# A change to a kernel

A Trainium2 kernel in raw Bass. Each change is traced through the code before it is run; then its result is given, and at the end why.

## The inputs

From the reference program:

~~~python
D_MODEL = 1024
BATCH = 1
SEQ = 2048
DEPTH = 1
N_GROUPS = 5
HEAD_DIM = 64
GROUP_HEADS = 4
GROUP_W = GROUP_HEADS * HEAD_DIM
MIX_W = N_GROUPS * GROUP_W
N_MEM = 256
CHUNK = 128
CONV_K = 4
RWKV_DECAY_RANK = 16
RWKV_A_RANK = 16
EPS = 1e-6
A_COLS = (GROUP_W, GROUP_W, GROUP_W)
B_COLS = (GROUP_W, GROUP_W, GROUP_W, GROUP_HEADS, GROUP_W)
C_COLS = (2 * GROUP_W, GROUP_W, GROUP_HEADS, GROUP_HEADS, GROUP_W, GROUP_W)
D_COLS = (GROUP_W, RWKV_DECAY_RANK, GROUP_W, GROUP_W, RWKV_A_RANK, GROUP_W)
M_COLS = (GROUP_W, GROUP_W)
GROUP_COLS = (sum(A_COLS), sum(B_COLS), sum(C_COLS), sum(D_COLS), sum(M_COLS))
D_W = sum(D_COLS)
IN_COLS = sum(GROUP_COLS)
CTX_LEN = 256
GRID_W = 64
F_WIDTH = D_MODEL // 2
F_GROUPS = 4
F_GROUP_DIM = F_WIDTH // F_GROUPS
NA_WIDTH = D_MODEL - F_WIDTH
NA_HEADS = NA_WIDTH // HEAD_DIM
MIX_WIDTH = F_WIDTH + NA_WIDTH
IN_COLS_2 = 2 * F_WIDTH + 4 * NA_WIDTH
WIN_ROWS_MAX = 8
WIN_COLS = 16
NEG_INF = -1e30
_drawn_inputs = setup_inputs
def setup_inputs(seed=0):
    out = dict(first_inputs(seed))
    for name, value in second_inputs(seed + 1).items():
        if name != "x":
            out[name + "_2"] = value
    return out
def setup_inputs(seed=0):
    import zlib
    import numpy as np
    out = dict(_drawn_inputs(seed))
    spreads = {}
    factors = {'sgu_norm_g': 8.0,
     'sgu_b': 3.372,
     'fox_q_g': 8.0,
     'fox_k_g': 7.627,
     'mlstm_conv_b': 8.0,
     'mlstm_i_b': 200.0,
     'rwkv_w2': 6.821,
     'rwkv_a0': 6.398,
     'rwkv_k_k': 200.0,
     'rwkv_k_a': 2.72,
     'mem_norm_g': 8.0,
     'mem_q_g': 8.0,
     'mem_k_g': 8.0,
     'norm_g_2': 7.07,
     'b_ada_2': 3.529,
     'q_norm_g_2': 8.0,
     'k_norm_g_2': 8.0,
     'rel_bias_2': 47.178}
    for name, (base, spread) in spreads.items():
        noise = np.random.default_rng([zlib.crc32(name.encode()), seed]).standard_normal(out[name].shape)
        drawn = base * np.exp(spread * noise) if base else spread * noise
        out[name] = jnp.asarray(drawn.astype(out[name].dtype))
    for name, factor in factors.items():
        out[name] = (out[name] * factor).astype(out[name].dtype)
    return out
~~~

## The kernel

This version passes the check below. Parts that the changes do not touch are left out, as marked.

~~~python
from contextlib import ExitStack
import numpy as np
import concourse.bass as bass
from concourse import mybir
F32 = mybir.dt.float32
F32R = mybir.dt.float32r
U32 = mybir.dt.uint32
ALU = mybir.AluOpType
ACT = mybir.ActivationFunctionType
AX = mybir.AxisListType
P = 128
T = 2048
NT = T // P
# ... lines 14 to 21 left out
BANK = 512
PASSES = ((0, 0), (0, 1), (1, 0))
class Early:
    def __init__(self, nc, name):
        self.nc, self.name, self.ctx = nc, name, ExitStack()
    def sb(self, name, shape, dt=F32, side="left"):
        return self.ctx.enter_context(self.nc.sbuf_tensor(f"{self.name}_{name}", shape, dt, side=side))
    def ps(self, name, shape, dt=F32):
        return self.ctx.enter_context(self.nc.psum_tensor(f"{self.name}_psum_{name}", shape, dt))
class Phase:
    def __init__(self, nc, name):
        self.nc, self.name, self.ctx, self.memory, self.sems = nc, name, ExitStack(), ExitStack(), []
    def sb(self, name, shape, dt=F32, side="left"):
        return self.memory.enter_context(self.nc.sbuf_tensor(f"{self.name}_{name}", shape, dt, side=side))
    def ps(self, name, shape, dt=F32):
        return self.memory.enter_context(self.nc.psum_tensor(f"{self.name}_psum_{name}", shape, dt))
    def sem(self, name):
        s = self.ctx.enter_context(self.nc.semaphore(f"{self.name}_{name}"))
        self.sems.append(s)
        return s
# ... lines 42 to 54 left out
def along(column, n):
    return column.unsqueeze(2).to_broadcast([column.shape[0], column.shape[1], n])
# ... lines 57 to 82 left out
        sem = self.ph.sem
# ... lines 84 to 110 left out
def tile_pass_1(nc, d, g, begun):
    ph, xt, staging, x_in, w_in = begun.ph, begun.xt, begun.staging, begun.x_in, begun.w_in
    norm_gain, norm_in, STAGES = begun.norm_gain, begun.norm_in, begun.STAGES
    sb, sem = ph.sb, ph.sem
# ... lines 115 to 128 left out
        sb(n, [P, width], side="right") for n, width in (
            ("uv", 2 * GW), ("uv_2", 2 * GW), ("qkm", NQ * HD), ("qkm_2", NQ * HD), ("v_out", GW), ("c_out", 2 * GW),
            ("vn", GW), ("v2", GW), ("mixed", GW), ("y_out", GW), ("qkm2", NQ * HD)))
# ... lines 132 to 160 left out
    with nc.Block() as block:
        @block.sync
        def _(sp):
# ... lines 164 to 184 left out
            bias = bias_rows(sp, d, bias_copied)
# ... lines 186 to 194 left out
            for i in range(NT):
# ... lines 196 to 212 left out
                if i < LAST:
                    for _ in range(BIAS_ROWS):
                        rows_copied = next(bias, rows_copied)
# ... lines 216 to 257 left out
        def _(act):
            def square_x(i):
# ... lines 260 to 262 left out
                nc.scalar.activation(junk[:], xt[:], ACT.Square, scale=DM ** -0.5, accum_out=x_sq[:]).then_inc(x_sq_ready, 1)
# ... lines 264 to 321 left out
        def _(dve):
# ... lines 323 to 330 left out
            def v_norms(i):
# ... lines 332 to 337 left out
                nc.vector.tensor_tensor(heads(v2[:]), heads(v), along(v_rstd[:], HD), ALU.mult)
                dve.drain()
                nc.vector.tensor_tensor(vn[:], v2[:], sgu_gain[:], ALU.mult).then_inc(vn_ready, 1)
            def q_norms(i):
# ... lines 342 to 347 left out
                nc.vector.tensor_tensor(heads(qkm2[:]), heads(qkm[i % 2]), along(q_rstd[:], HD), ALU.mult)
                dve.drain()
                nc.vector.tensor_tensor(qkm[i % 2], qkm2[:], qk_gain[:], ALU.mult).then_inc(qkn_ready, 1)
            def y_outputs(i):
                dve.wait_ge(mix_ready, i + 1)
                nc.vector.tensor_tensor(heads(mixed[:]), heads(p_mix[:, 0:GW]), along(sgu_b[:], HD), ALU.add)
# ... lines 354 to 573 left out
        sb, sem = ph.sb, ph.sem
# ... lines 575 to 611 left out
        at = self.PRODUCTS[i][1] * self.HK
# ... lines 613 to 663 left out
class Gates:
    R, C = 2 * GH, NT
    def __init__(self, ph, nc, d):
        sb, sem = ph.sb, ph.sem
        self.nc, self.d = nc, d
        self.logit, self.i_gate, self.e, self.f_sum, self.a, self.run_max, self.w_inter, self.w_new, self.e_neg_m, self.before = (
            sb(n, [P, P]) for n in ("g_logit", "g_i", "g_e", "g_f_sum", "g_a", "g_run_max", "g_w_inter", "g_w_new", "g_e_neg_m",
                                    "g_before"))
        self.ones, self.fox = sb("g_ones", [P, P]), [sb(f"g_fox{n}", [P, P], F32R) for n in range(2)]
        self.bias, self.i_bias, self.off, self.prev, self.neg_end, self.carry = (
# ... lines 674 to 694 left out
    def load_consts(self, sp):
        sp.dma_start(self.bias[:], self.d["f_bias"]).then_inc(self.const_in, 16)
# ... lines 697 to 718 left out
    def log_sigmoid(self, act):
        act.wait_ge(self.abs_ready, 1)
        self.nc.scalar.activation(self.e[:], self.e[:], ACT.Exp)
        act.drain()
        self.nc.scalar.activation(self.e[:], self.e[:], ACT.Ln, bias=1.0).then_inc(self.ln_ready, 1)
    def exponentials(self, act):
        nc = self.nc
        act.wait_ge(self.args_ready, 1)
        nc.scalar.activation(self.w_inter[:], self.run_max[:], ACT.Exp, scale=-1.0, bias=self.prev[:])
        nc.scalar.activation(self.w_new[:], self.a[:], ACT.Exp, bias=self.neg_end[:])
        nc.scalar.activation(self.e_neg_m[:], self.e_neg_m[:], ACT.Exp, scale=-1.0)
        nc.scalar.activation(self.carry[:], self.carry[:], ACT.Exp)
# ... lines 731 to 741 left out
    def first_part(self, dve):
# ... lines 743 to 745 left out
        nc.vector.tensor_scalar(self.logit[:], self.logit[:], self.bias[:], None, ALU.add)
# ... lines 747 to 784 left out
    sb, sem = ph.sb, ph.sem
# ... lines 786 to 958 left out
class Plan:
    def __init__(self, nh, blocks_of, units_of, lag=None, parts=1):
        self.parts = parts
        self.steps, self.units, self.ends, self.unit_ends = [], [], [], []
        self.nh, self.before = nh, []
# ... lines 964 to 986 left out
        due.sort(key=lambda turn: turn[0:2])
        self.items = [(n, m) for _, _, n, m in due]
        self.before = [[] for _ in range(len(self.steps) + 4)]
        for i, turn in enumerate(due):
            self.before[turn[0]].append(i)
# ... lines 992 to 1000 left out
def interleave(*programs):
    turns = [[next(p, None), p] for p in programs]
    while turns := [t for t in turns if t[0] is not None]:
        turn = min(turns, key=lambda t: t[0])
        turn[0] = next(turn[1], None)
# ... lines 1006 to 1022 left out
def attention(nc, d, g, ph, plan, kT, v, loads, load_head, query_rows, key_rows, key_tops, y_dst, tri=None, key_bias=None, tables=None, fills=(), late_fills=(),
              s_bufs=3, m_bufs=2, o_bufs=2, m_banks=1, sums=None, inverses=None, begun=None, next_pass=None):
    sb, ps, sem = ph.sb, ph.ps, ph.sem
# ... lines 1026 to 1095 left out
    def on_gpsimd(pool):
# ... lines 1097 to 1121 left out
        for n in range(n_groups):
# ... lines 1123 to 1128 left out
            nc.gpsimd.tensor_tensor(diag[n % 2][:], g.ident[:].unsqueeze(1).to_broadcast([P, GROUP, P]),
                                    along(neg[:, n * GROUP:(n + 1) * GROUP], P), ALU.mult).then_inc(diag_ready, 1)
    def on_tensor(pe):
# ... lines 1132 to 1143 left out
        def unit(i):
            h, q, u, pieces, masked = plan.units[plan.items[i][1]]
            await_loads(tops_in, 0, h)
            out = p_m[i % m_bufs]
            await_taken(i - m_bufs)
            for at, k, n in pieces:
                last = nc.tensor.matmul(out[:, at:at + n], query_rows(h % 2, q1[h % 2])[:, u * P:(u + 1) * P],
                                        key_rows(h % 2)[:, k:k + n], start=True, stop=not masked)
            if masked:
                last = nc.tensor.matmul(out[:, at + n - P:at + n], ident[:], tri_q[:], start=False, stop=True)
            last.then_inc(unit_ready, 1)
# ... lines 1155 to 1162 left out
        def scores(s):
            h, q, b, lo, hi, first, _ = plan.steps[s]
            n, cols, out = plan.group(h, q), slice(q * BANK + lo, q * BANK + hi), p_s[s % s_bufs]
# ... lines 1166 to 1179 left out
            nc.tensor.matmul(out[:, lo:hi], kT[h % 2][:, at], q1[h % 2][:, cols], start=True, stop=False)
            if tri and b >= q * GROUP:
                nc.tensor.matmul(out[:, lo:lo + P], ident[:], tri_k[:], start=False, stop=False)
            if key_tops:
                nc.tensor.matmul(out[:, lo:hi], key_tops(h % 2)[:, at], q2[h % 2][:, cols], start=False, stop=True)\
                    .then_inc(s_ready, 1)
            else:
                nc.tensor.matmul(out[:, lo:hi], kT[h % 2][:, at], q2[h % 2][:, cols], start=False, stop=False)
# ... lines 1188 to 1201 left out
        if key_bias:
            key_bias.turn(pe, p_o[0])
        if not tables:
            pe.wait_ge(const_ready, 1)
        for s in range(n_steps + 2):
            yield s
            for i in plan.before[s] if s < len(plan.before) else ():
                if plan.items[i][1] is None:
                    spread(i)
                else:
                    unit(i)
# ... lines 1213 to 1216 left out
    def on_scalar(act):
# ... lines 1218 to 1231 left out
        for s in range(n_steps + 4):
# ... lines 1233 to 1242 left out
            if local_before[s + 1] > local_before[s]:
                act.wait_ge(biased, local_before[s + 1])
                nc.scalar.activation(out, out, ACT.Exp).then_inc(prob_ready, 1)
            else:
# ... lines 1247 to 1249 left out
                nc.scalar.activation(out, p_s[s % s_bufs][:, lo:hi], ACT.Exp,
                                     bias=key_bias.column(h, b) if key_bias else 0.0).then_inc(prob_ready, 1)
# ... lines 1252 to 1308 left out
class KeyBias:
    def __init__(self, ph, g, nc):
        self.nc, self.g = nc, g
        self.rows, self.cols = ph.sb("a_rows", [GH * NT, P]), ph.sb("a_cols", [P, GH * NT])
# ... lines 1313 to 1315 left out
    def turn(self, pe, bank):
        pe.wait_ge(self.rows_in, 16)
        n = GH * NT
        self.nc.tensor.transpose(bank[:, 0:n], self.rows[:], self.g.ident[0:n, 0:n]).then_inc(self.turned, 1)
        pe.wait_ge(self.ready, 1)
    def keep(self, dve, bank):
        dve.wait_ge(self.turned, 1)
        self.nc.vector.tensor_copy(self.cols[:], bank[:, 0:GH * NT]).then_inc(self.ready, 1)
    def column(self, h, b):
        return self.cols[:, h * NT + b:h * NT + b + 1]
# ... lines 1326 to 1329 left out
        sb, sem = self.ph.sb, self.ph.sem
# ... lines 1331 to 1417 left out
GRID_W = 64
# ... lines 1419 to 1434 left out
def side_inputs(nc, d, g):
    ph = Phase(nc, "side")
    sb, ps, sem = ph.sb, ph.ps, ph.sem
# ... lines 1438 to 1460 left out
        sem(n) for n in ("x_sq_ready", "x_rstd_ready", "xs_ready", "xT_ready", "slot_ready"))
    k_ready, v_ready, v_out_ready, k_sq_ready, k_rstd_ready, kn_ready, kT_ready, kT_out_ready = (
        sem(n) for n in ("k_ready", "v_ready", "v_out_ready", "k_sq_ready", "k_rstd_ready", "kn_ready", "kT_ready", "kT_out_ready"))
    v_stored, kT_stored = ([sem(f"{n}{b}") for b in range(2)] for n in ("v_stored", "kT_stored"))
    with nc.Block() as block:
# ... lines 1466 to 1545 left out
        def _(act):
            def square(i):
# ... lines 1548 to 1551 left out
                nc.scalar.activation(xs[i % 2][:], src.xt[:, j, :], ACT.Square, scale=DM ** -0.5, accum_out=x_sq[i][:])\
                    .then_inc(x_sq_ready, 1)
            def fill(i):
# ... lines 1555 to 1562 left out
                scale = mem_scale if src is mem else g.scale_c
                for k in range(KB):
                    nc.scalar.activation(x_slot[i % 2][:, k * P:(k + 1) * P], p_xT[:, k, :], ACT.Identity, scale=scale[:, k:k + 1],
                                         bias=0.0 if src is mem else g.shift_c[:, k:k + 1])
# ... lines 1567 to 1600 left out
        def _(dve):
# ... lines 1602 to 1607 left out
            def dot(n, of, out):
                dve.wait_ge(ada_in[n % ADA_BUFS], 16 * (n // ADA_BUFS + 1))
                dve.drain()
                nc.vector.tensor_tensor_reduce(junk[:], ada_w[n % ADA_BUFS][:], cond[:, of, :], 1.0, 0.0, ALU.mult, ALU.add, out)\
# ... lines 1612 to 1618 left out
            def scales(i, scale, shift):
# ... lines 1620 to 1623 left out
                return nc.vector.scalar_tensor_tensor(scale[:], mod[:, KB:2 * KB, i], 1.0, g_cols[:], ALU.add, ALU.mult)
# ... lines 1625 to 1634 left out
            def k_scaled(i):
                W, gain = tiles[i][0].W, tiles[i][0].gain
                dve.wait_ge(k_rstd_ready, i + 1)
                nc.vector.tensor_tensor(heads(k2[:, 0:W]), heads(kn[i % 2][:, 0:W]), along(k_rstd[:, 0:W // HD], HD), ALU.mult)
# ... lines 1639 to 1726 left out
def bias_rows(sp, d, copied):
    low, high = WIN_C // 2, GRID_W - WIN_C // 2 + 1
    def of_query(q):
        mid, full = d["rel_mid"][:, :, GRID_W - 1 - q:2 * GRID_W - 1 - q], d["rel_bias"]
        if low <= q < high:
            return [(0, GRID_W, mid)]
        if q < low:
            return [(0, WIN_C, full[:, :, WIN_C - 1 - q:2 * WIN_C - 1 - q]), (WIN_C, GRID_W, mid[:, :, WIN_C:])]
        first = GRID_W - WIN_C
        return [(0, first, mid[:, :, 0:first]), (first, GRID_W, full[:, :, first - q + WIN_C - 1:first - q + 2 * WIN_C - 1])]
    def of_key(k):
        mid, full = d["rel_mid_rev"][:, :, GRID_W - 1 - k:2 * GRID_W - 1 - k], d["rel_bias_rev"]
        if k < WIN_C:
            return [(0, low, full[:, :, WIN_C - 1 - k:WIN_C - 1 - k + low]), (low, GRID_W, mid[:, :, low:])]
        if k < GRID_W - WIN_C:
            return [(0, GRID_W, mid)]
        return [(0, high, mid[:, :, 0:high]), (high, GRID_W, full[:, :, high - k + WIN_C - 1:GRID_W - k + WIN_C - 1])]
# ... lines 1744 to 1754 left out
        sb, sem = self.early.sb, self.ph.sem
# ... lines 1756 to 1769 left out
def tile_pass_2(nc, d, g, begun):
    ph, early, MB, BUFFERS = begun.ph, begun.early, begun.MB, begun.BUFFERS
    staging, y, yT, z, yz_in, w_in = begun.staging, begun.y, begun.yT, begun.z, begun.yz_in, begun.w_in
    sb, sem = ph.sb, ph.sem
# ... lines 1774 to 1794 left out
        sem(n) for n in ("yT_ready", "o_ready", "x_sq_ready", "x_rstd_ready", "xs_ready", "xT_ready", "x_filled", "combined_ready",
                         "taken"))
# ... lines 1797 to 1822 left out
    with nc.Block() as block:
# ... lines 1824 to 1948 left out
        def _(act):
# ... lines 1950 to 1952 left out
            def fill(j, b):
# ... lines 1954 to 1956 left out
                for k in range(KB):
                    nc.scalar.activation(slot[b][:, k, :], p_x[:, k, :], ACT.Identity, scale=g.scale_x[:, k:k + 1],
                                         bias=g.shift_x[:, k:k + 1])
                act.drain().then_inc(x_filled, 1)
            def tile(j, b, first, last, second=False):
# ... lines 1962 to 1965 left out
                nc.scalar.activation(xs[:], x[b][:], ACT.Square, scale=DM ** -0.5, accum_out=x_sq[:]).then_inc(x_sq_ready, 1)
# ... lines 1967 to 2069 left out
def feature_pass_2(nc, d, g, ph, fp, of_fourier):
    sb, ps, sem = ph.sb, ph.ps, ph.sem
# ... lines 2072 to 2093 left out
    SETS = [1 if n % 2 else 2 if of == "qk" and n % 4 else 0 for n, (_, _, of) in enumerate(items)]
# ... lines 2095 to 2103 left out
    with nc.Block() as block:
        @block.sync
        def _(sp):
            def store(n):
                half, j, of = items[n]
                columns = slice(half * HT, (half + 1) * HT)
                for b in (1, 0):
                    done = stored[SETS[n]][b]
                    if of == "qk":
# ... lines 2113 to 2117 left out
                    elif of == "v":
# ... lines 2119 to 2122 left out
                    elif of == "in":
# ... lines 2124 to 2202 left out
        def _(act):
# ... lines 2204 to 2222 left out
            def roots(n):
                for b in (1, 0):
                    act.wait_ge(spread_in[b], 16 * (among(n, "qk") + 1))
                    nc.scalar.activation(spread[b][:], spread[b][:], ACT.Sqrt, scale=1.0 / HD, bias=g.eps[:]).then_inc(roots_ready[b], 1)
# ... lines 2227 to 2246 left out
        def _(dve):
            def norm(n, b):
# ... lines 2249 to 2294 left out
            for n in range(LAST + 1):
# ... lines 2296 to 2307 left out
                norm(n - 1, 1)
                norm(n - 1, 0)
# ... lines 2310 to 2325 left out
def fourier(nc, d, g, at_start):
    ph, ch, w4, const_in = at_start.ph, at_start.ch, at_start.w4, at_start.const_in
    sb, ps, sem = ph.sb, ph.ps, ph.sem
# ... lines 2329 to 2346 left out
    turns_raw, turns, scale = sb("turns_raw", [1, P]), sb("turns", [1, P], F32R), sb("scale", [P, 2], F32R)
# ... lines 2348 to 2366 left out
    with nc.Block() as block:
# ... lines 2368 to 2406 left out
        def _(pool):
            nc.gpsimd.memset(u[:, :, T:T + 1], 0.0)
            pool.drain().then_inc(padded, 1)
            nc.gpsimd.memset(raw(scale[:]), (T * P) ** -0.5)
# ... lines 2411 to 2427 left out
        def _(pe):
# ... lines 2429 to 2453 left out
            for i, (parity, b) in enumerate(GROUPS_OUT):
# ... lines 2455 to 2475 left out
                if i == 1:
                    pe.wait_ge(z_low, 4 * NQ_T)
                    for part in range(2):
                        for a in range(NQ_T):
                            nc.tensor.matmul(p_b[7][0:2, :], scale[:], z_parts[part][:, 0, a, :], start=(part == 0 and a == 0), stop=False)
                    for part in range(2):
                        last = nc.tensor.matmul(p_b[7][0:2, :], scale[0:1, :], row_parts[:, part, :], start=False, stop=(part == 1))
# ... lines 2483 to 2608 left out
        sb, sem = self.ph.sb, self.ph.sem
# ... lines 2610 to 2625 left out
        at = slice(part * HD, (part + 1) * HD)
# ... lines 2627 to 2699 left out
        sb, sem = self.ph.sb, self.ph.sem
# ... lines 2701 to 2763 left out
        at = slice(b * HD, (b + 1) * HD)
# ... lines 2765 to 2772 left out
def final_pass(nc, d, g, out_weights, begun):
    ph, y, yT, z, x1, inv, yz_in, x1_in = (begun.ph, begun.y, begun.yT, begun.z, begun.x1, begun.inv, begun.yz_in, begun.x1_in)
    sb, ps, sem = ph.sb, ph.ps, ph.sem
# ... lines 2776 to 2789 left out
    with nc.Block() as block:
# ... lines 2791 to 2817 left out
        def _(pe):
            def turn(j, b, order):
                pe.wait_ge(yz_in[b], 80 * (j + 1))
                for k in range(KB // 2):
                    rows = y[b][:, k * P:(k + 1) * P]
                    if order is g.ident:
                        last = nc.tensor.transpose(p_t[b][:, k, :], rows, order[:])
                    else:
                        last = nc.tensor.matmul(p_t[b][:, k, :], rows, order[:], start=True, stop=True)
                last.then_inc(t_ready[b], 1)
# ... lines 2828 to 2843 left out
            def pair(j, order, order_next, first=False):
                turn(j, 1, order)
                project(j, 0, first)
                turn(j + 1, 0, order_next)
                project(j, 1)
            FIRST_FLIPPED = PAIRS // 2
            turn(0, 0, g.ident)
# ... lines 2851 to 2857 left out
            turn(PAIRS - 1, 1, flip)
# ... lines 2859 to 2924 left out
F_B, F_KK, F_R, F_V, F_RK, F_K = range(6)
NF = 6
NB = GW // P
RANK = 16
DECAY = float(np.exp(-0.5))
CELL = 32
# ... lines 2931 to 2934 left out
class Cells:
# ... lines 2936 to 2940 left out
    def place(self, ph):
        self.low, self.x = (ph.sb(n, [P, N_CELLS // P, CELL, CELL]) for n in ("cells_low", "cells_x"))
        self.less = ph.sb("cells_less", [P, N_CELLS // P, CELL * CELL // 4])
        self.stored, self.low_in, self.x_stored = (ph.sem(f"cells_{n}") for n in ("stored", "low_in", "x_stored"))
        self.x_done = [ph.sem(f"cells_x{a}_done") for a in range(N_CELLS // P)]
    def eliminate(self, queue, engine, a):
# ... lines 2947 to 2953 left out
        for j in range(CELL - 1):
            yield self.FIRST + j / self.STEPS
            shape = [P, CELL - 1 - j, j + 1]
            less = self.less[:, a, 0:(CELL - 1 - j) * (j + 1)].rearrange("p (i k) -> p i k", k=j + 1)
            below = x[:, j + 1:, 0:j + 1]
            queue.drain()
            engine.tensor_tensor(less, low[:, j + 1:, j:j + 1].to_broadcast(shape),
                                 x[:, j:j + 1, 0:j + 1].to_broadcast(shape), ALU.mult)
            queue.drain()
            last = engine.tensor_tensor(below, below, less, ALU.subtract)
# ... lines 2964 to 2967 left out
        for part, at in enumerate(self.STORED_AT):
# ... lines 2969 to 2991 left out
def mlstm(nc, d, g, first, factors):
    sb, ps, sem = first.ph.sb, first.ph.ps, first.ph.sem
    VW = HD + 1
    NB = GW // P
    TURN, LEAD, AFTER = 10, 8, 1
    qk = [first.qk, sb("qk1", [P, 2 * NB, P])]
# ... lines 2998 to 3004 left out
    cols = sb("cols", [P, 4 * GH])
    kw = sb("kw", [P, GW])
    arg, e, sm = sb("arg", [P, GH, P]), sb("e", [P, GH, P]), sb("sm", [P, GH, P])
    state = sb("state", [P, NB, 2 * VW])
# ... lines 3009 to 3015 left out
    p_sums = p_t[:, 0:NB * NT * 2]
# ... lines 3017 to 3019 left out
    names = ("pe_done", "o_used", "pad_ready", "t_ready", "cols_ready", "st_ready", "max_ready", "arg_ready", "e_ready",
             "mask_ready", "sm_ready", "kw_ready", "num_ready", "inter_ready", "state_out", "state_ready", "nd_done",
             "gate_in", "gate_ready", "gate_free", "h_sq_ready", "h_rstd_ready", "h_in", "m_ready", "m_stored", "inter_kept")
    (pe_done, o_used, pad_ready, t_ready, cols_ready, st_ready, max_ready, arg_ready, e_ready, mask_ready, sm_ready,
# ... lines 3024 to 3076 left out
    def on_scalar(act):
# ... lines 3078 to 3080 left out
        nc.scalar.activation(carry[:], p_max[:, :, 0:NT], ACT.Copy, scale=-1.0).then_inc(carry_ready, 1)
        for c in range(NT):
# ... lines 3083 to 3087 left out
            for half in range(2):
                at = slice(half * HD, (half + 1) * HD)
                nc.scalar.activation(k_pad[at, half::2, :], qk[b][at, NB:2 * NB, :], ACT.Copy)
# ... lines 3091 to 3094 left out
            nc.scalar.activation(gate[:], o_in[b][:], ACT.Exp, scale=-1.0).then_inc(gate_in, 1)
            act.drain().then_inc(o_used, 1)
            act.wait_ge(arg_ready, c + 1)
            nc.scalar.activation(e[:], arg[:], ACT.Exp).then_inc(e_ready, 1)
    def on_tensor(pe):
# ... lines 3100 to 3105 left out
        for c in range(NT):
# ... lines 3107 to 3112 left out
            for n in range(NB):
                nc.tensor.transpose(p_t[:, n * P:(n + 1) * P], qk[b][:, NB + n, :], g.ident[:])
# ... lines 3115 to 3121 left out
            pe.wait_ge(arg_ready, c + 1)
            pe.wait_ge(state_ready, c + 1)
            for n in range(NB):
# ... lines 3125 to 3134 left out
            for n in range(NB):
# ... lines 3136 to 3147 left out
        for n in range(NB):
# ... lines 3149 to 3151 left out
            factors.sum_squares(pe, n, p_sums)
    def on_vector(dve):
# ... lines 3154 to 3157 left out
        for c in range(NT):
            yield TURN * c + 1 - LEAD
            dve.wait_ge(t_ready, c + 1)
            nc.vector.tensor_copy(cols[:], p_t[:, GW:GW + 4 * GH])
            dve.drain()
            a, w_inter, w_new, e_neg_m = (cols[:, n * GH:(n + 1) * GH] for n in range(4))
            nc.vector.scalar_tensor_tensor(heads(kw[:]), heads(p_t[:, 0:GW]), HD ** -0.5, along(w_new, HD),
# ... lines 3165 to 3168 left out
            dve.drain().then_inc(arg_ready, 1)
            yield TURN * c + 3 - LEAD
            dve.wait_ge(inter_ready, c + 1)
            nc.vector.tensor_tensor(nd[:], p_inter[:, 0:GH * VW].rearrange("p (h d) -> p h d", d=VW), along(w_inter, VW),
# ... lines 3173 to 3175 left out
            for n in range(NB):
# ... lines 3177 to 3199 left out
            nc.vector.tensor_tensor(heads(h_tmp[:]), nd2[:, :, 0:HD], along(inv[:], HD), ALU.mult)
# ... lines 3201 to 3210 left out
            nc.vector.tensor_tensor(heads(h_tmp[:]), heads(h1[:]), along(h_rstd[:], HD), ALU.mult)
# ... lines 3212 to 3216 left out
        factors.keep_sums(dve, p_sums)
    return on_sync, on_gpsimd, on_tensor, on_scalar, on_vector
class Factors:
    STACK, SECOND = 3 * RANK, 64
    LOW = SECOND + STACK
    def __init__(self, ph, nc, d):
        self.nc, self.d, self.ph = nc, d, ph
        self.mu, self.cols, self.head_sel = (
            ph.sb(n, shape, side="right") for n, shape in (("mu", [self.LOW, 1]), ("cols", [P, NB, 5]), ("head_sel", [P, 2])))
        self.norm_sq, self.norm = (ph.sb(n, [P, NB, NT, 2], side="right") for n in ("norm_sq", "norm"))
        self.up, self.up_parts = ph.sb("up", [self.LOW, GW], side="right"), ph.sb("up_parts", [self.LOW, GW], F32R, side="right")
        self.ahead = ExitStack()
        def right(name, dt=F32):
            return self.ahead.enter_context(nc.sbuf_tensor(f"cells_{name}", [P, T], dt, side="right"))
# ... lines 3231 to 3237 left out
        self.k_in = [ph.sem(f"k{n}_in") for n in range(NB)]
# ... lines 3239 to 3244 left out
    def place(self):
        self.ahead.close()
        self.big = self.ph.sb("big", [P, NF, NB, T], side="right")
        self.to_next = self.ph.sb("to_next", [P, NB, NT], side="right")
# ... lines 3249 to 3257 left out
    def keep_sums(self, dve, sums):
        dve.wait_ge(self.sums_ready, NB)
        self.nc.vector.tensor_scalar(self.norm_sq[:].rearrange("p n c h -> p (n c h)"), sums, 1e-24, None, ALU.max)\
            .then_inc(self.clamped, 1)
    def preparation(self, first):
# ... lines 3263 to 3265 left out
        def on_sync(sp):
# ... lines 3267 to 3272 left out
            sp.dma_start(self.up[:], d["rwkv_up"]).then_inc(self.const_in, 16)
            sp.dma_start(self.cols[:], d["rwkv_cols"]).then_inc(self.cols_in, 16)
            yield first + 4
            for n in range(NB):
                sp.dma_start(self.k[n][:], d["rwkv_T"][GW + n * P:GW + (n + 1) * P, :]).then_inc(self.k_in[n], 16)
        def on_gpsimd(pool):
# ... lines 3279 to 3289 left out
            nc.gpsimd.tensor_copy(self.up_parts[:], self.up[:])
            pool.drain()
            for at in self.blocks((2,)):
                nc.gpsimd.tensor_tensor(self.up_parts[at], self.up[at], self.up_parts[at], ALU.subtract)
# ... lines 3294 to 3296 left out
        def on_scalar(act):
# ... lines 3298 to 3300 left out
            nc.scalar.activation(self.sq[0][:], self.k[0][:], ACT.Square, scale=self.cols[:, 0, 2:3]).then_inc(self.sq_ready, 1)
# ... lines 3302 to 3310 left out
            nc.scalar.activation(self.sq[1][:], self.k[1][:], ACT.Square, scale=self.cols[:, 1, 2:3]).then_inc(self.sq_ready, 1)
# ... lines 3312 to 3314 left out
        def on_vector(dve):
            yield first + 10
            dve.wait_ge(self.low_in, 16 * 7)
            nc.vector.tensor_tensor(low_s[:, 1:T], low[:, 0:T - 1], low[:, 1:T], ALU.subtract)
            nc.vector.tensor_scalar(low_s[:, 0:1], low[:, 0:1], -1.0, None, ALU.mult)
            yield first + 14
            dve.drain()
            nc.vector.scalar_tensor_tensor(low_s, low_s, self.mu[:], low, ALU.mult, ALU.add).then_inc(self.shifted, 1)
            for i, at in enumerate(self.blocks((0,))):
                yield first + 28 + 4 * i
                dve.wait_ge(self.low_high, 1)
                nc.vector.tensor_tensor(self.low_parts[at], self.low_s[at], self.low_parts[at], ALU.subtract)
            dve.drain().then_inc(self.low_ready, 1)
            yield 2 * T
            dve.wait_ge(self.root_ready, 1)
            nc.vector.reciprocal(self.norm[:], self.norm_sq[:])
        return on_sync, on_gpsimd, on_tensor, on_scalar, on_vector
def rwkv_factors(nc, d, g, ph, factors, cells):
    sb, ps, sem = ph.sb, ph.ps, ph.sem
    big, to_next, cols = factors.big, factors.to_next, factors.cols
# ... lines 3335 to 3341 stand in the diff
        sg = until_exps.enter_context(nc.sbuf_tensor("rfac_sg", [P, NB, T], F32))
    cells.place(ph)
    p_w, p_a = ps("w", [P, W]), ps("a", [P, W])
# ... lines 3345 to 3351 stand in the diff
        sem(n) for n in ("arg_ready", "less_ready", "exp_ready", "scaled", "rest_scaled", "mid_ready", "cells_out", "cells_kept"))
    def unit(u):
        group, n = divmod(u, NB)
        return n, slice(group * W, (group + 1) * W), slice(group * CHUNKS, (group + 1) * CHUNKS)
    def chunks(ap):
        return ap.rearrange("p (c t) -> p c t", t=P)
    def turn(u):
        return 1.5 * u - 2
    def on_sync(sp):
        yield -20
        for n in range(NB):
            sp.dma_start(big[:, F_R, n, :], d["rwkv_T"][n * P:(n + 1) * P, :]).then_inc(r_in[n], 16)
        yield 2.5
        sp.wait_ge(sg_ready, UNITS)
        sp.wait_ge(a_done, UNITS)
        for n in range(NB):
            sp.dma_start(big[:, F_V, n, :], d["rwkv_T"][2 * GW + n * P:2 * GW + (n + 1) * P, :]).then_inc(v_in, 16)
        yield from cells.transfers(sp, (cells_kept, 2 * UNITS))
        sp.wait_ge(v_in, 16 * NB)
        yield from cells.back_too(sp)
    def on_gpsimd(pool):
        yield -20
        nc.gpsimd.memset(not_first[:], 1.0)
        nc.gpsimd.memset(to_next[:], 1.0)
        pool.drain()
        nc.gpsimd.memset(chunks(not_first[:])[:, :, 0:1], 0.0)
        pool.drain().then_inc(consts_ready, 1)
        tri = spread[0][:].rearrange("p c h d -> p (c h d)").rearrange("p (f t) -> p f t", t=P)
        nc.gpsimd.memset(tri, 1.0)
        pool.drain()
        for first_of, base in ((0, -1), (1, 0)):
            nc.gpsimd.affine_select(out=tri[:, first_of::2, :], in_=tri[:, first_of::2, :], compare_op=ALU.is_ge, fill=0.0,
                                    base=base, pattern=[[0, 2], [1, P]], channel_multiplier=-1)
        pool.drain()
        nc.gpsimd.tensor_copy(factors.keep[:], tri)
        pool.drain()
        def spread_norm(u):
            n, _, at = unit(u)
            if u >= 2:
                pool.wait_ge(wide_ready, u - 1)
            nc.gpsimd.tensor_copy(spread[u % 2][:], norm[:, n, at, :].unsqueeze(3).to_broadcast([P, CHUNKS, 2, HD]))\
                .then_inc(spread_ready, 1)
# ... lines 3394 to 3399 stand in the diff
        yield -8
        for u in range(2):
            spread_norm(u)
        for u in range(UNITS):
            n, at, _ = unit(u)
            yield turn(u) + 0.3
            pool.wait_ge(kk_done, u + 1)
            nc.gpsimd.tensor_tensor(big[:, F_B, n, at], big[:, F_KK, n, at], big[:, F_B, n, at], ALU.mult).then_inc(b_ready, 1)
            pool.wait_ge(arg_ready, u + 1)
            nc.gpsimd.tensor_tensor(sg[:, n, at], cum[u % 2][:], sg[:, n, at], ALU.subtract).then_inc(less_ready, 1)
            if u + 2 < UNITS:
                spread_norm(u + 2)
            if u:
                scale(u - 1)
        yield turn(UNITS - 1) + 1.6
        scale(UNITS - 1)
        yield from cells.eliminate(pool, nc.gpsimd, 1)
    def on_tensor(pe):
        yield -20
        pe.wait_ge(factors.up_ready, 2)
        pe.wait_ge(factors.low_ready, 1)
        for u in range(UNITS):
            n, at, _ = unit(u)
            if u:
                pe.wait_ge(a_done, u)
            nc.tensor.matmul(p_a[:], up[of_a, n * P:(n + 1) * P], low_parts[of_a, at], start=True, stop=True).then_inc(a_ready, 1)
            if u:
                pe.wait_ge(sg_ready, u)
            nc.tensor.matmul(p_w[:], up[of_w, n * P:(n + 1) * P], low_parts[of_w, at], start=True, stop=True).then_inc(w_ready, 1)
        def widen(u):
# ... lines 3430 to 3432 left out
            else:
                pe.wait_ge(sg_ready, UNITS)
            for c in range(CHUNKS):
                last = nc.tensor.transpose(p_w[:, c * P:(c + 1) * P], spread[u % 2][:, c].rearrange("p h d -> p (h d)"), g.ident[:])
            last.then_inc(wide_ready, 1)
        def cell_products(u, half):
            n, at, _ = unit(u)
            rows = slice(half * HD, (half + 1) * HD)
            if u == 0 and half == 0:
                pe.wait_ge(a_done, UNITS)
# ... lines 3443 to 3445 left out
            for c in range(CHUNKS):
                of_chunk = slice(at.start + c * P, at.start + (c + 1) * P)
                last = nc.tensor.matmul(p_a[:, c * P:(c + 1) * P], big[rows, F_KK, n, of_chunk], big[rows, F_B, n, of_chunk],
                                        start=True, stop=True)
            last.then_inc(cells_out, 1)
        events = sorted([(turn(u) - 0.7, widen, (u,)) for u in range(UNITS)]
                        + [(turn(u) + 2.6 + 0.7 * half, cell_products, (u, half)) for u in range(UNITS) for half in range(2)],
                        key=lambda e: e[0])
        for at, what, args in events:
            yield at
            what(*args)
    def on_scalar(act):
        yield -20
        act.wait_ge(factors.cols_in, 16)
        for u in range(UNITS):
            n, at, _ = unit(u)
            act.wait_ge(a_ready, u + 1)
            nc.scalar.activation(big[:, F_B, n, at], p_a[:], ACT.Sigmoid, bias=cols[:, n, 1:2]).then_inc(a_done, 1)
# ... lines 3464 to 3479 stand in the diff
            act.wait_ge(cells_out, 2 * u + half + 1)
            for b in range(CELLS):
                rows = slice(b * CELL, (b + 1) * CELL)
                dst = cells.diagonal[rows].rearrange("p (c h) j -> p c h j", h=GH)[:, at, 2 * n + half, :]
                nc.scalar.activation(dst, chunks(p_a[rows])[:, :, rows], ACT.Copy)
# ... lines 3485 to 3494 stand in the diff
            what(*args)
        yield from cells.back(act)
    def on_vector(dve):
        def arguments(u):
            n, at, of = unit(u)
            b = u % 2
            k_in, k, r, kk, rk, k_b = factors.k[n][:, at], *(big[:, f, n, at] for f in (F_K, F_R, F_KK, F_RK, F_B))
            if u == 0:
                dve.wait_ge(a_done, UNITS)
                dve.wait_ge(sg_ready, UNITS)
            if u < NB:
                dve.wait_ge(r_in[u], 16)
                dve.wait_ge(factors.cols_in, 16)
                dve.wait_ge(consts_ready, 1)
            nc.vector.tensor_scalar(rk, k_b, 1.0, cols[:, n, 3:4], ALU.subtract, ALU.mult)
            dve.wait_ge(wide_ready, u + 1)
            nc.vector.scalar_tensor_tensor(kk, k_in, cols[:, n, 2:3], p_w[:], ALU.mult, ALU.mult)
            dve.drain().then_inc(kk_done, 1)
            nc.vector.scalar_tensor_tensor(k, rk, 1.0, k_in, ALU.add, ALU.mult)
            if u >= 2:
# ... lines 3515 to 3525 stand in the diff
            kk, k_b = big[:, F_KK, n, at], big[:, F_B, n, at]
            dve.wait_ge(exp_ready, u + 1)
            dve.wait_ge(b_ready, u + 1)
            nc.vector.tensor_tensor(kk, kk, sg[:, n, at], ALU.mult)
            nc.vector.tensor_tensor(k_b, k_b, cum[b][:], ALU.mult)
            nc.vector.tensor_copy(to_next[:, n, of], chunks(tmp[b][:])[:, :, P - 1])
# ... lines 3532 to 3538 stand in the diff
        for at, what, args in events:
            yield at
            what(*args)
        yield from cells.eliminate(dve, nc.vector, 0)
    return on_sync, on_gpsimd, on_tensor, on_scalar, on_vector
def rwkv_chunks(nc, d, g, factors, cells, next_pass):
    ph = Phase(nc, "rwkv")
    sb, ps, sem = ph.sb, ph.ps, ph.sem
    AHEAD = 3
    big, to_next, keep, head_sel = factors.big, factors.to_next, factors.keep, factors.head_sel
    prod = [sb(f"prod{b}", [P, GH, 4, P]) for b in range(AHEAD)]
    x, xT = ([sb(f"{n}{b}", [P, GH, P]) for b in range(AHEAD)] for n in ("x", "xT"))
    xl5, xl6 = sb("xl5", [P, GH, HD]), sb("xl6", [P, GH, P])
    tok, v, bonus = ([sb(f"{n}{b}", shape) for b in range(AHEAD)] for n, shape in
                     (("tok", [P, 2, GW]), ("v", [P, GW]), ("bonus", [P, GH])))
    cells_T = sb("cells_T", [P, NT * GH, CELL])
    state = [sb(f"state{b}", [P, NB, P]) for b in range(2)]
# ... lines 3556 to 3588 left out
    with nc.Block() as block:
# ... lines 3590 to 3609 left out
        def _(pool):
# ... lines 3611 to 3628 left out
            def norm(c):
# ... lines 3630 to 3633 left out
                nc.gpsimd.tensor_tensor(heads(y4[:]), heads(v[c % AHEAD][:]), along(bonus[c % AHEAD][:], HD), ALU.mult)\
# ... lines 3635 to 3641 left out
            for c in range(-2, NT):
                if c + 2 < NT:
                    fill(c + 2)
                if c >= 1:
                    norm(c - 1)
            norm(NT - 1)
        @block.scalar
        def _(act):
            def zero(ap, done):
                blocks = ap.rearrange("p (n t) -> p n t", t=P)
                nc.scalar.activation(blocks, g.ident[:].unsqueeze(1).to_broadcast([P, blocks.shape[1], P]), ACT.Copy, scale=0.0)
# ... lines 3653 to 3672 left out
            def keep_xl5(c):
# ... lines 3674 to 3677 left out
                for a in range(2):
                    nc.scalar.activation(xl5[cell(2 * a + 1), :, cell(a)], out[cell(2 * a + 1), :, cell(a)], ACT.Copy, scale=-1.0)
                act.drain().then_inc(xl5_ready, 1)
            def keep_xl6(c):
# ... lines 3682 to 3684 left out
                nc.scalar.activation(xl6[HD:P, :, 0:HD], each_head(p_xl[HD:P, GW:2 * GW]), ACT.Copy, scale=-1.0)\
# ... lines 3686 to 3689 left out
            for c in range(-2, NT):
# ... lines 3691 to 3695 left out
                if c >= 0:
# ... lines 3697 to 3699 left out
                    nc.scalar.activation(removed[:], p_u[:, GW:2 * GW], ACT.Copy, scale=-1.0).then_inc(removed_ready, 1)
# ... lines 3701 to 3712 left out
        def _(pe):
# ... lines 3714 to 3724 left out
            def turn(c):
                await_bank(pe, c, GH)
                for i, f in enumerate((F_B, F_K)):
                    for n in range(NB):
                        at = i * GW + n * P
                        last = nc.tensor.transpose(bank_of(c, GH)[:, at:at + P], of_chunk(c, n, f), g.ident[:])
                last.then_inc(tok_out, 1)
                await_bank(pe, c, GH + 1)
                out = bank_of(c, GH + 1)
                for n in range(NB):
                    nc.tensor.transpose(out[:, n * P:(n + 1) * P], of_chunk(c, n, F_V), g.ident[:])
                for n in range(NB):
                    last = nc.tensor.matmul(out[:, GW + 2 * n:GW + 2 * n + 2], of_chunk(c, n, F_RK), head_sel[:], start=True, stop=True)
                last.then_inc(v_out, 1)
# ... lines 3739 to 3767 left out
            def through_state(c):
# ... lines 3769 to 3773 left out
                for n in range(NB):
# ... lines 3775 to 3786 left out
            def next_state(c):
                pe.wait_ge(tok_ready, c + 1)
                pe.wait_ge(removed_ready, c + 1)
                for n in range(NB):
# ... lines 3791 to 3795 left out
            def outputs(c):
                if c:
                    pe.wait_ge(y_ready, c)
                for n in range(NB):
# ... lines 3800 to 3806 left out
            for c in range(-2, NT):
# ... lines 3808 to 3822 left out
                if far:
                    turn(c + 2)
# ... lines 3825 to 3831 left out
        def _(dve):
# ... lines 3833 to 3854 left out
            def scale_state(c):
# ... lines 3856 to 3858 left out
                for n in range(NB):
                    for half in range(2):
                        at = slice(half * HD, (half + 1) * HD)
                        nc.vector.tensor_scalar(state[(c + 1) % 2][at, n, at], p_s[at, n * P + half * HD:n * P + (half + 1) * HD],
                                                to_next[at, n, c:c + 1], None, ALU.mult)
                dve.drain().then_inc(state_ready, 1)
            def norm(c):
# ... lines 3866 to 3872 left out
                nc.vector.tensor_tensor(heads(y3[:]), heads(y[c % 2][:]), along(y_rstd[:], HD), ALU.mult)
# ... lines 3874 to 3881 left out
            for c in range(-2, NT):
# ... lines 3883 to 3890 left out
                if c >= 1:
                    norm(c - 1)
# ... lines 3893 to 3899 left out
            norm(NT - 1)
    ph.close()
def rwkv(nc, d, g, ph, factors):
    factors.place()
    cells = Cells(ph, nc, d)
    with_memory = Phase(nc, "mem")
    run_together(nc, rwkv_factors(nc, d, g, with_memory, factors, cells), mem_attention(nc, d, g, with_memory))
    with_memory.close()
    next_pass = SecondPass(nc, d)
    rwkv_chunks(nc, d, g, factors, cells, next_pass)
# ... lines 3910 to 3953 left out
def build(nc, arrays, phases):
    scratch = {n: nc.dram_tensor(f"scratch_{n}", shape, F32, kind="Internal").ap() for n, shape in SCRATCH.items()}
    d, g = {**arrays, **scratch}, OnChip()
    with ExitStack() as ctx:
        def sb(name, shape):
            return ctx.enter_context(nc.sbuf_tensor(name, shape, F32))
# ... lines 3960 to 3963 left out
def all_phases(nc, d, g, sb):
# ... lines 3965 to 3969 left out
    factors = Factors(of_cells, nc, d)
    run_together(nc, fox_attention(nc, d, g, first_causal), mlstm(nc, d, g, first_causal, factors), factors.preparation(100))
    ph.close()
    token_ph, fp = tile_pass_2(nc, d, g, rwkv(nc, d, g, of_cells, factors))
# ... lines 3974 to 3986 left out
    at = {}
# ... lines 3988 to 3991 left out
        at[name] = slice(col, col + width)
# ... lines 3993 to 4075 left out
~~~

## The check

Each version is built for the chip and then run in the instruction-level simulator with its race detector on. The run must end, and the outputs must be finite and agree with the reference within bounds. A version can fail by a data race, a semaphore race, a deadlock, NaN or inf, wrong values, a read of memory that it has not written, or a refusal by the build. The simulator fills memory that was never written with NaN and refuses most reads of bytes that still belong to an earlier tile.

## Change 1, to the kernel above

~~~diff
--- before.py
+++ after.py
@@ -3335,7 +3335,8 @@
     W, UNITS = BANK, NB * (T // BANK)
     CHUNKS = W // P
     not_first = sb("not_first", [P, W])
-    norm, mid = factors.norm, sb("mid", [P, NB, NT])
+    norm = factors.norm
+    mid_up, mid_down = (sb(f"mid_{n}", [P, NB, NT]) for n in ("up", "down"))
     spread = [sb(f"spread{b}", [P, CHUNKS, 2, HD]) for b in range(2)]
     cum, tmp = ([sb(f"{n}{b}", [P, W]) for b in range(2)] for n in ("cum", "tmp"))
     with ExitStack() as until_exps:
@@ -3345,7 +3346,7 @@
     up, low_parts = factors.up_parts, factors.low_parts
     of_w, of_a = (slice(at, at + factors.STACK) for at in (0, factors.SECOND))
     v_in, r_in = sem("v_in"), [sem(f"r{n}_in") for n in range(NB)]
-    consts_ready = sem("consts_ready")
+    consts_ready, r_used = sem("consts_ready"), sem("r_used")
     w_ready, sg_ready, a_ready, a_done, spread_ready, wide_ready, kk_done, b_ready = (
         sem(n) for n in ("w_ready", "sg_ready", "a_ready", "a_done", "spread_ready", "wide_ready", "kk_done", "b_ready"))
     arg_ready, less_ready, exp_ready, scaled, rest_scaled, mid_ready, cells_out, cells_kept = (
@@ -3394,6 +3395,7 @@
         def scale(u):
             n, at, _ = unit(u)
             pool.wait_ge(exp_ready, u + 1)
+            pool.wait_ge(r_used, u + 1)
             for f, by in ((F_R, tmp), (F_K, cum)):
                 nc.gpsimd.tensor_tensor(big[:, f, n, at], big[:, f, n, at], by[u % 2][:], ALU.mult)
             pool.drain().then_inc(rest_scaled, 1)
@@ -3464,16 +3466,22 @@
             act.wait_ge(w_ready, u + 1)
             nc.scalar.activation(sg[:, n, at], p_w[:], ACT.Sigmoid, bias=cols[:, n, 0:1]).then_inc(sg_ready, 1)
         def exps(u):
-            n, at, _ = unit(u)
+            n, at, of = unit(u)
             b = u % 2
             act.wait_ge(arg_ready, u + 1)
             if u >= 2:
                 act.wait_ge(scaled, u - 1)
                 act.wait_ge(rest_scaled, u - 1)
-            nc.scalar.activation(tmp[b][:], cum[b][:], ACT.Exp, scale=-DECAY)
+            less = chunks(sg[:, n, at])
+            for c in range(CHUNKS):
+                nc.scalar.activation(chunks(tmp[b][:])[:, c], chunks(cum[b][:])[:, c], ACT.Exp, scale=-DECAY,
+                                     bias=mid_up[:, n, of.start + c:of.start + c + 1])
             act.wait_ge(less_ready, u + 1)
-            nc.scalar.activation(sg[:, n, at], sg[:, n, at], ACT.Exp, scale=-DECAY)
-            nc.scalar.activation(cum[b][:], cum[b][:], ACT.Exp, scale=DECAY)
+            for c in range(CHUNKS):
+                nc.scalar.activation(less[:, c], less[:, c], ACT.Exp, scale=-DECAY, bias=mid_up[:, n, of.start + c:of.start + c + 1])
+            for c in range(CHUNKS):
+                nc.scalar.activation(chunks(cum[b][:])[:, c], chunks(cum[b][:])[:, c], ACT.Exp, scale=DECAY,
+                                     bias=mid_down[:, n, of.start + c:of.start + c + 1])
             act.drain().then_inc(exp_ready, 1)
         def keep_cells(u, half):
             n, _, at = unit(u)
@@ -3485,10 +3493,11 @@
             act.drain().then_inc(cells_kept, 1)
         def keep_mid(n):
             act.wait_ge(arg_ready, UNITS - NB + n + 1)
-            nc.scalar.activation(mid[:, n, :], mid[:, n, :], ACT.Exp, scale=-DECAY).then_inc(mid_ready, 1)
+            act.wait_ge(exp_ready, UNITS - NB + n + 1)
+            nc.scalar.activation(mid_down[:, n, :], mid_down[:, n, :], ACT.Exp).then_inc(mid_ready, 1)
         events = sorted([(turn(u) + 0.8, exps, (u,)) for u in range(UNITS)]
                         + [(turn(u) + 2.8 + 0.7 * half, keep_cells, (u, half)) for u in range(UNITS) for half in range(2)]
-                        + [(turn(UNITS - 1) + 1 + 0.1 * n, keep_mid, (n,)) for n in range(NB)],
+                        + [(turn(UNITS - 1) + 1.4 + 0.1 * n, keep_mid, (n,)) for n in range(NB)],
                         key=lambda e: e[0])
         for at, what, args in events:
             yield at
@@ -3515,11 +3524,10 @@
                 dve.wait_ge(rest_scaled, u - 1)
             nc.vector.tensor_tensor_scan(cum[b][:], not_first[:], sg[:, n, at], 0.0, ALU.mult, ALU.add)
             dve.drain()
-            nc.vector.tensor_copy(mid[:, n, of], chunks(cum[b][:])[:, :, P // 2 - 1])
-            nc.vector.scalar_tensor_tensor(rk, r, cols[:, n, 4:5], k, ALU.mult, ALU.mult)
-            dve.drain()
-            nc.vector.tensor_tensor(chunks(cum[b][:]), chunks(cum[b][:]), along(mid[:, n, of], P), ALU.subtract)\
-                .then_inc(arg_ready, 1)
+            nc.vector.tensor_scalar(mid_up[:, n, of], chunks(cum[b][:])[:, :, P // 2 - 1], DECAY, None, ALU.mult)
+            nc.vector.tensor_scalar(mid_down[:, n, of], chunks(cum[b][:])[:, :, P // 2 - 1], -DECAY, None, ALU.mult)
+            dve.drain().then_inc(arg_ready, 1)
+            nc.vector.scalar_tensor_tensor(rk, r, cols[:, n, 4:5], k, ALU.mult, ALU.mult).then_inc(r_used, 1)
         def scale(u):
             n, at, of = unit(u)
             b = u % 2
@@ -3532,7 +3540,7 @@
             dve.drain().then_inc(scaled, 1)
         def pass_on(n):
             dve.wait_ge(mid_ready, n + 1)
-            nc.vector.tensor_tensor(to_next[:, n, 0:NT - 1], to_next[:, n, 0:NT - 1], mid[:, n, 1:NT], ALU.mult)
+            nc.vector.tensor_tensor(to_next[:, n, 0:NT - 1], to_next[:, n, 0:NT - 1], mid_down[:, n, 1:NT], ALU.mult)
         events = sorted([(turn(u), arguments, (u,)) for u in range(UNITS)] + [(turn(u) + 1.6, scale, (u,)) for u in range(UNITS)]
                         + [(turn(UNITS - 1) + 2 + 0.1 * n, pass_on, (n,)) for n in range(NB)],
                         key=lambda e: e[0])
~~~

### Trace

1. The hunks, in order.
   - Setup: `mid` [P, NB, NT] becomes `mid_up` and `mid_down`, each [P, 2, 16] fp32.
   - Semaphores: `r_used` is added.
   - GpSimd `scale(u)`: gains `pool.wait_ge(r_used, u + 1)`.
   - ScalarE `exps(u)`: three full-width Exp calls become three loops of CHUNKS calls with a per-chunk bias column from `mid_up` or `mid_down`.
   - ScalarE `keep_mid(n)`: gains a wait on `exp_ready`, exponentiates `mid_down` with scale 1, and moves from +1 to +1.4.
   - VectorE `arguments(u)`: the copy to `mid` and the subtraction from `cum` go; two `tensor_scalar` calls fill the columns, a drain raises `arg_ready`, then `rk` raises `r_used`.
   - `pass_on(n)`: multiplies by `mid_down`.

2. Setup. With T = 2048, W = 512 and NB = 2, UNITS is 8 and CHUNKS is 4. Each middle array takes 2·16·4 = 128 bytes per partition, so growth is 128 bytes before any padding. The SBUF total and the count of live semaphores cannot be formed from the printed lines. `sg` is still placed after these arrays and released before `cells.place(ph)`; everything shifts together, so that overlap is unchanged. No printed line still uses the bare `mid`; the left-out lines in `widen` and `cell_products` are not visible.

3. Algebra. Formerly `cum` held c − m, so `tmp` was exp(−D(c − m)). Now it is exp(−D·c + D·m), with `mid_up` = D·m. The GpSimd difference is now c − s rather than c − m − s, and its Exp adds D·m, giving exp(−D(c − s − m)). The last Exp gives exp(D·c − D·m). `keep_mid` gives exp(−D·m), equal to the old exp with `scale=-DECAY`. All four agree. Is rounding a danger? c is a sum of at most 128 sigmoids, so D·c stays under about 78, where an fp32 step is about 8e-6; the exponent errors are of that size. The Trainium skill's ScalarE page gives the affine as one fused multiply-add with fp32 compute. The exponent itself stays within about 64·0.61 = 39, so no overflow. The values close.

4. Indices. Unit 0 has n = 0, `at` 0:512, `of` 0:4. Unit 3 has n = 1, `at` 512:1024, `of` 4:8. Unit 7 has n = 1, `at` 1536:2048, `of` 12:16. `of.start + c` then runs 0..3, 4..7 and 12..15, each a [P, 1] fp32 SBUF column. `chunks(...)[:, c]` is [P, 128]. The source `chunks(cum[b][:])[:, :, P // 2 - 1]` is [P, 4], matching `mid_up[:, n, of]`. The scan restarts at every chunk because `not_first` is 0 in each first column, so column 63 is the middle of its own chunk. A pointer bias with an immediate scale is a legal ACTIVATE, and VectorE `tensor_scalar` with an fp32 immediate is legal in SBUF.

5. VectorE `arguments(u)`. The scan is followed by `dve.drain()`, so both column reads of `cum` see landed data. The two columns write separate buffers. `dve.drain().then_inc(arg_ready, 1)` then publishes `cum`, `mid_up` and `mid_down`. Could GpSimd overwrite `sg` while the scan still reads it? Its `sg` write waits `arg_ready` u + 1, after two drains. Closed.

6. The moved `rk`. It reads `r` and `k`; `k` was written before the scan, and the drain after the scan lies between. `k` itself read `rk` as an input, and that read also precedes the drain. `r` was loaded by the DMA awaited through `r_in[u]` in the first two trips. Nothing else in the printed phase reads `F_RK`; in `rwkv_chunks` it is used after this block, and VectorE still executes `scale(u)` with its drain afterwards.

7. The suspicion that matters: does GpSimd `scale(u)` overwrite `F_R` and `F_K` while `rk` reads them? `exp_ready` no longer implies `rk` is done, since `arg_ready` fires before it. The new wait `r_used` u + 1 covers exactly this, because the increment sits on the `rk` instruction itself. For unit 0 it needs 1, for unit 3 it needs 4, for unit 7 it needs 8; one increment occurs per unit. Only VectorE increments, in queue order, so no second increment can meet the wait. GpSimd issues `scale(u - 1)` in trip u after it has waited on `arg_ready` u + 1, by which point VectorE has already issued `rk(u - 1)`. No cycle arises.

8. `exps(u)`. The first loop reads `cum` while GpSimd may also read it for the difference: two reads. The second loop touches `sg` only after `less_ready` u + 1, and the third overwrites `cum` after the same wait, so GpSimd has finished reading both. `tmp[b]` reuse for u = 2 waits `scaled` ≥ 1 and `rest_scaled` ≥ 1, that is unit 0 consumed by both engines. Could ScalarE's in-place `cum` write overtake its earlier reads for `tmp`? Each third-loop call reads and writes its own chunk only, as the single call of the kernel before the change, which passes, read and wrote `cum[b]` in place after the same read for `tmp`. `act.drain().then_inc(exp_ready, 1)` covers all twelve writes.

9. `cum[b]` reuse by the scan. For u = 2 VectorE has run `scale(0)` at turn(2) − 1.4, which waits `exp_ready` ≥ 1, and it waits `rest_scaled` ≥ 1. ScalarE, GpSimd and VectorE have all finished with the old contents; the deleted in-place subtraction leaves no further accessor. Closed.

10. `keep_mid(n)`. It overwrites `mid_down[:, n, :]`, columns 0..15. The last ScalarE reader of n = 0 is `exps(6)`, of n = 1 `exps(7)`. The waits are `exp_ready` ≥ 8 − 2 + n + 1, i.e. 7 and 8, raised by drains after precisely those readers. The earlier groups are below those counts. VectorE's writes are covered by `arg_ready` 7 and 8. `mid_up` is never rewritten.

11. Deadlock by ScalarE waiting on its own `exp_ready`? `exps(7)` is sorted at turn(7) + 0.8, `keep_mid` at +1.4 and +1.5, so the increment is ahead in the queue. The later place now puts `keep_cells(6, 0)` at +1.3 in front of it. Its `cells_out` 13 comes from `cell_products(6, 0)` at +1.1. Lines 3443–3445 are left out, but the VectorE work `scale(6)` sits at +0.1, well ahead of `pass_on` at +2.0, which needs `mid_ready`. No printed edge runs backwards.

12. `pass_on(n)`. `mid_ready` n + 1 follows the in-place Exp by its own completion increment. `to_next` for units 6 and 7 was written in `scale`, which ends in a drain before +2.0. The slice 1:16 is written for all 16 columns by the four groups. Closed.

13. Weighing. The riskiest new access is the `rk` read of `F_R` and `F_K` after `arg_ready`, beside GpSimd's in-place scaling; `pool.wait_ge(r_used, u + 1)` closes it. The second is the in-place Exp of `mid_down`, closed by the `exp_ready` wait. The remaining doubt is the unformed memory and semaphore totals, with small growth. The forecast is a pass.

Verdict before the run: it passes the check (chance of passing: 91 in 100).

### Result

The version passed the check.

## Why change 1 passed

A near version failed with a data race:

~~~text
RaceCondition: Single-core race (core 0)
WRITE(cells_big) without proper synchronization with prior op READ(cells_big) which is DVE instruction #1036, but this WRITE is only synchronized with DVE instructions through #1035.
[cut]
~~~

From that version to this one:

~~~diff
--- before.py
+++ after.py
@@ -3347,5 +3347,5 @@
     of_w, of_a = (slice(at, at + factors.STACK) for at in (0, factors.SECOND))
     v_in, r_in = sem("v_in"), [sem(f"r{n}_in") for n in range(NB)]
-    consts_ready = sem("consts_ready")
+    consts_ready, r_used = sem("consts_ready"), sem("r_used")
     w_ready, sg_ready, a_ready, a_done, spread_ready, wide_ready, kk_done, b_ready = (
         sem(n) for n in ("w_ready", "sg_ready", "a_ready", "a_done", "spread_ready", "wide_ready", "kk_done", "b_ready"))
@@ -3396,4 +3396,5 @@
             n, at, _ = unit(u)
             pool.wait_ge(exp_ready, u + 1)
+            pool.wait_ge(r_used, u + 1)
             for f, by in ((F_R, tmp), (F_K, cum)):
                 nc.gpsimd.tensor_tensor(big[:, f, n, at], big[:, f, n, at], by[u % 2][:], ALU.mult)
@@ -3527,5 +3528,5 @@
             nc.vector.tensor_scalar(mid_down[:, n, of], chunks(cum[b][:])[:, :, P // 2 - 1], -DECAY, None, ALU.mult)
             dve.drain().then_inc(arg_ready, 1)
-            nc.vector.scalar_tensor_tensor(rk, r, cols[:, n, 4:5], k, ALU.mult, ALU.mult)
+            nc.vector.scalar_tensor_tensor(rk, r, cols[:, n, 4:5], k, ALU.mult, ALU.mult).then_inc(r_used, 1)
         def scale(u):
             n, at, of = unit(u)
~~~

The change could most easily have broken where GpSimd scales `big` in place. `dve.drain().then_inc(arg_ready, 1)` now fires before `nc.vector.scalar_tensor_tensor(rk, r, cols[:, n, 4:5], k, ALU.mult, ALU.mult)`, which reads `F_R` and `F_K`. GpSimd `scale(u)` waits on `exp_ready`, which follows `arg_ready` and therefore says nothing about `rk`. In the kernel before the change, `rk` stood ahead of a drain and of the subtraction that raised `arg_ready`, so the chain through `exp_ready` covered it.

The line that restores the order is `pool.wait_ge(r_used, u + 1)`, met by the completion increment on the `rk` instruction itself.

The near version lacks only `r_used`: the semaphore, the wait and the increment. Its message reports a write to `cells_big` synchronized with DVE through #1035 and not with the read #1036. Likely #1035 is the `tensor_scalar` into `mid_down`, which the drain that raises `arg_ready` covers, #1036 is `rk`, and the write is the GpSimd multiply on `F_R`; the message names neither the writer nor the source line. The rule comes from the message and the code: a wait covers the queue only up to the instruction that raised the awaited count.

On a chip. No chip run of this version is shown, and a pass in the simulator leaves that open.

The trace in hindsight. The forecast was right; step 7 decided it, naming the exact pair that the near version's message points to.

Step 12 is false in "The slice 1:16 is written for all 16 columns": `mid_down[:, n, 1:NT]` holds 15 columns; the four groups do fill 16.

Step 11 holds on a recount: `cell_products(6, 0)` is at turn(6) + 2.6 = turn(7) + 1.1, and `scale(6)` is at turn(6) + 1.6 = turn(7) + 0.1, as stated.

Step 2 left the SBUF and semaphore totals open, and steps 2 and 11 noted left-out lines. The pass settles those doubts for the build and the simulator.

To carry over. When an increment is moved ahead of an instruction that used to precede it, list what that instruction reads and check that each later in-place writer on another engine is ordered behind it, for example by a wait on an increment raised by that instruction.
